# A change to a kernel

A Trainium2 kernel in raw Bass. Each change is traced through the code before it is run; then its result is given, and at the end why.

## The inputs

From the reference program:

~~~python
D_MODEL = 1024
BATCH = 1
SEQ = 256
DEPTH = 2
CHUNK = 64
N_A_LAYERS = max(1, DEPTH // 2)
N_B_LAYERS = DEPTH - N_A_LAYERS
N_HEADS = 16
HEAD_DIM = D_MODEL // N_HEADS
Q_BLOCK = 128
CONV_K = 31
N_EXPERTS = 16
N_GROUPS = 4
EXPERTS_PER_GROUP = N_EXPERTS // N_GROUPS
TOP_K = 2
D_EXPERT = D_MODEL
MOE_BLOCK = 256
ALPHA = (2.0 * DEPTH) ** 0.25
BETA = (8.0 * DEPTH) ** -0.25
LN_EPS = 1e-5
kernel_name = "yoco_conformer_fox_grouped_moe_deepnorm"
_drawn_inputs = setup_inputs
def setup_inputs(seed: int = 0) -> dict:
    key = jax.random.key(seed)
    ks = jax.random.split(key, 32)
    D, H, F, E = D_MODEL, N_HEADS, D_EXPERT, N_EXPERTS
    f32 = jnp.float32
    def nrm(i, shape, scale):
        return jax.random.normal(ks[i], shape, f32) * scale
    w_kvf = jnp.concatenate([
        nrm(20, (D, D), D ** -0.5),
        nrm(21, (D, D), BETA * D ** -0.5),
        nrm(22, (D, H), 0.1 * D ** -0.5)], axis=1)
    return {
        "x": nrm(0, (BATCH, SEQ, D), 1.0),
        "c": nrm(1, (BATCH, D), 1.0),
        "w_ada": nrm(2, (DEPTH, D, 6 * D), 0.1 * D ** -0.5),
        "b_ada": nrm(3, (DEPTH, 6 * D), 0.01),
        "ln_mix_g": 1.0 + nrm(4, (DEPTH, D), 0.02),
        "ln_mix_b": nrm(5, (DEPTH, D), 0.02),
        "ln_ffn_g": 1.0 + nrm(6, (DEPTH, D), 0.02),
        "ln_ffn_b": nrm(7, (DEPTH, D), 0.02),
        "w_pw1": nrm(8, (N_A_LAYERS, D, 2 * D), D ** -0.5),
        "b_pw1": nrm(9, (N_A_LAYERS, 2 * D), 0.01),
        "w_dw": nrm(10, (N_A_LAYERS, CONV_K, 1, D), CONV_K ** -0.5),
        "b_dw": nrm(11, (N_A_LAYERS, D), 0.01),
        "conv_ln_g": 1.0 + nrm(12, (N_A_LAYERS, D), 0.02),
        "conv_ln_b": nrm(13, (N_A_LAYERS, D), 0.02),
        "w_pw2": nrm(14, (N_A_LAYERS, D, D), BETA * D ** -0.5),
        "b_pw2": nrm(15, (N_A_LAYERS, D), 0.01),
        "w_ada_kv": nrm(16, (D, 2 * D), 0.1 * D ** -0.5),
        "b_ada_kv": nrm(17, (2 * D,), 0.01),
        "w_kvf": w_kvf,
        "b_f": 1.0 + 4.0 * jax.random.uniform(ks[23], (H,), f32),
        "w_q": nrm(24, (N_B_LAYERS, D, D), D ** -0.5),
        "w_o": nrm(25, (N_B_LAYERS, D, D), BETA * D ** -0.5),
        "router_w": nrm(26, (D, E), D ** -0.5),
        "router_b": nrm(27, (E,), 0.01),
        "w_gate": nrm(28, (DEPTH, E, D, F), D ** -0.5),
        "w_up": nrm(29, (DEPTH, E, D, F), D ** -0.5),
        "w_down": nrm(30, (DEPTH, E, F, D), BETA * F ** -0.5),
    }
def setup_inputs(seed=0):
    import zlib
    import numpy as np
    out = dict(_drawn_inputs(seed))
    spreads = {}
    factors = {'b_pw1': 3.617, 'conv_ln_g': 3.615, 'b_ada_kv': 4.046}
    for name, (base, spread) in spreads.items():
        noise = np.random.default_rng([zlib.crc32(name.encode()), seed]).standard_normal(out[name].shape)
        drawn = base * np.exp(spread * noise) if base else spread * noise
        out[name] = __import__('jax').numpy.asarray(drawn.astype(out[name].dtype))
    for name, factor in factors.items():
        out[name] = (out[name] * factor).astype(out[name].dtype)
    return out
~~~

## The kernel

This version passes the check below. Parts that the changes do not touch are left out, as marked.

~~~python
import collections
import math
from contextlib import ExitStack
import concourse.bass as bass
from concourse import mybir
F32 = mybir.dt.float32
I32 = mybir.dt.int32
ALU = mybir.AluOpType
ACT = mybir.ActivationFunctionType
AX = mybir.AxisListType
P = 128
BANK = 512
SMALL = 32
LARGE = 64
# ... lines 15 to 17 left out
def trunk_kernel(nc, x, c, w_ada, b_ada, ln_mix_g, ln_mix_b, ln_ffn_g, ln_ffn_b,
# ... lines 19 to 21 left out
    DEPTH, E, D, F = w_gate.shape
    SEQ = x.shape[1]
# ... lines 24 to 26 left out
    GROUPS, PER = 4, 4
    TT = SEQ // P
    KD = D // P
# ... lines 30 to 39 left out
    ADA_G = 4
# ... lines 41 to 45 left out
    L_ADAKV = L_PW2 + 2
    L_ADA1_G0 = L_ADAKV + ADA_G
# ... lines 48 to 80 left out
    wide_ada = [[w_ada[l, :, g * 2048:(g + 1) * 2048].rearrange("(p j k) f -> j p k f", j=ADA_G, k=2)
                 for g in range(3)] for l in range(DEPTH)]
    wide_kv = w_ada_kv.rearrange("(p j k) f -> j p k f", j=ADA_G, k=2)
# ... lines 84 to 94 left out
    with ctx:
        def sb(name, shape, dt=F32):
            return ctx.enter_context(nc.sbuf_tensor(name, shape, dt))
        def sem(name):
            return ctx.enter_context(nc.semaphore(name))
# ... lines 100 to 103 left out
        hs = sb("hs", [P, TT, D])
        work = sb("work", [P, 7168 + KD * SEQ])
        hT = work[:, 7168:7168 + KD * SEQ].rearrange("p (k t) -> p k t", k=KD)
        modv = [sb(f"modv{l}", [P, 3, BANK]) for l in range(DEPTH)]
        modkv = sb("modkv", [P, 1, BANK])
        lnrows = sb("lnrows", [P, D])
# ... lines 110 to 116 stand in the diff
        ident = sb("ident", [P, P])
        before = sb("before", [P, P])
        upto = sb("upto", [P, P])
        ones = sb("ones", [P, P])
        ones_d = sb("ones_d", [P, P])
        lane = sb("lane", [P, 32])
# ... lines 123 to 145 stand in the diff
        at = [0]
        def part(n, **kw):
            a = work[:, at[0]:at[0] + n]
            at[0] += n
            return a.rearrange(kw["to"], **{k: v for k, v in kw.items() if k != "to"}) if kw else a
        Xg = part(BANK)
        XT = part(KH * P, to="p (k c) -> p k c", k=KH)
        hh = part(BANK)
        hhT = part(KH * P)
        yb = part(BANK)
        G = part(TT * LARGE, to="p (t s) -> p t s", t=TT)
        GW = part(TT * P, to="p (t c) -> p t c", t=TT)
        GWT = part(SEQ)
        assert at[0] <= 7168 + KD * SEQ - EXTRA * KH * D
        spare = work[:, 7168 + KD * SEQ - KH * D:7168 + KD * SEQ]
# ... lines 161 to 164 left out
        brow = part(D)
# ... lines 166 to 176 left out
        hflat = hs[:, :, :].rearrange("p t d -> p (t d)")
# ... lines 178 to 181 left out
        PS = ctx.enter_context(nc.psum_tensor("PS", [P, 8, BANK], F32))
        B_GATE, B_UP, B_Y, B_M = 4, 5, 6, 7
# ... lines 184 to 187 left out
        consts = sem("consts")
# ... lines 189 to 192 left out
        later_in = sem("later_in")
# ... lines 194 to 210 left out
        ada_added = sem("ada_added")
# ... lines 212 to 223 left out
        var_done = sem("var_done")
        csd_ready = sem("csd_ready")
        cnorm_ready = sem("cnorm_ready")
        z_ready = sem("z_ready")
        y_ready = sem("y_ready")
# ... lines 229 to 234 stand in the diff
        sel_ready = sem("sel_ready")
        pos_done = sem("pos_done")
        routed = sem("routed")
        G_built = sem("G_built")
        GW_built = sem("GW_built")
# ... lines 240 to 253 left out
        GWT_copied = sem("GWT_copied")
        down_done = sem("down_done")
        yb_copied = sem("yb_copied")
# ... lines 257 to 285 left out
                     ("conv", (3, 4), (22, 2), 9), ("conv", (4,), (11,), 20))
        SHIFTS = 7
        def shifted(n):
            tile = hT[:, :, :].rearrange("p k t -> p (k t)")
            return tile[:, (n % SHIFTS) * SHIFTED:(n % SHIFTS + 1) * SHIFTED]
# ... lines 291 to 299 stand in the diff
        block = ctx.enter_context(nc.Block())
        @block.sync
        def _(sp):
            def load(index, source):
                if index in opens:
# ... lines 305 to 312 left out
                sp.dma_start(slot(index).rearrange("p (k f) -> p k f", k=source.shape[1]),
                             source).then_inc(landed[home[index]], 16)
            def load_wide(index, w):
                for j in range(ADA_G):
# ... lines 317 to 320 left out
            def load_experts(index, l):
                for e in range(E):
                    for m, (w, h) in enumerate(((gate_h, 0), (up_h, 0), (gate_h, 1), (up_h, 1),
                                                (down_h, 0), (down_h, 1))):
                        load(index + 6 * e + m, w[l * E + e, h])
# ... lines 326 to 332 left out
            load_wide(L_ADA1_G0, wide_ada[1][0])
# ... lines 334 to 342 left out
        def _(pool):
            pool.memset(modv[0][:, :, :], 0.0).then_inc(mods_zeroed, 1)
            pool.memset(modv[1][:, :, :], 0.0).then_inc(mods_zeroed, 1)
            pool.memset(modkv[:, :, :], 0.0).then_inc(mods_zeroed, 1)
            pool.memset(ident[:, :], 0.0).then_inc(consts, 1)
            pool.memset(before[:, :], 1.0).then_inc(consts, 1)
            pool.memset(upto[:, :], 1.0).then_inc(consts, 1)
            pool.memset(cmask[:, :], 0.0).then_inc(consts, 1)
            pool.memset(ones[:, :], 1.0).then_inc(consts, 1)
            pool.memset(ones_d[:, :], 1.0 / D).then_inc(consts, 1)
            pool.memset(plus1[:, :], 1.0).then_inc(consts, 1)
# ... lines 354 to 363 stand in the diff
                               pattern=[[1, P]], channel_multiplier=-1).then_inc(consts, 1)
            pool.affine_select(out=upto[:, :], in_=upto[:, :], compare_op=ALU.is_ge, fill=0.0, base=0,
                               pattern=[[1, P]], channel_multiplier=-1).then_inc(consts, 1)
            pool.affine_select(out=cmask[:, :], in_=cmask[:, :], compare_op=ALU.is_ge, fill=MASKED, base=0,
                               pattern=[[-1, P]], channel_multiplier=1).then_inc(consts, 1)
            pool.tensor_copy(slot1[:, :], slot1i).then_inc(consts, 1)
            pool.wait_ge(consts, CONSTS - 6)
            pool.memset(plus1[0:64, 0:1], 0.0).then_inc(consts, 1)
            pool.wait_ge(consts, CONSTS - 5)
            pool.memset(plus1[64:P, 1:2], 0.0).then_inc(consts, 1)
            pool.wait_ge(consts, CONSTS - 4)
            for s in range(4):
                pool.tensor_copy(lane[32 * s:32 * s + 32, :], ident[32 * s:32 * s + 32, 32 * s:32 * s + 32]).then_inc(consts, 1)
            pool.wait_ge(consts, CONSTS)
            for h in range(2):
                pool.dma_start(rw[:, KH * h:KH * (h + 1), :],
                              router_w[HALF * h:HALF * (h + 1), :].rearrange("(p k) e -> p k e", p=P)).then_inc(router_in, 16)
            pool.dma_start(rbias[:, :], router_b.rearrange("(o e) -> o e", o=1).to_broadcast([P, E])).then_inc(router_in, 16)
# ... lines 382 to 387 left out
            for i, f in enumerate(CONV_PE):
                if i >= 2:
                    pool.wait_ge(shift_used, 4 * (i - 1))
                for q in range(4):
                    last = pool.tensor_tensor(stacks(i)[:, q], lane[:, :].unsqueeze(1).to_broadcast([P, FOURS, 32]),
                                              taps4[:, q, f, :].unsqueeze(2).to_broadcast([P, FOURS, 32]), ALU.mult)
# ... lines 394 to 396 left out
            def free_tiles(l):
                pool.wait_ge(routed, l + 1)
                with pool.Fori(0, E) as e:
                    blocks = pool.value_load(blocks_i[0:1, bass.ds(e, 1)], min_val=1, max_val=SEQ // SMALL)
# ... lines 401 to 410 left out
        def _(act):
# ... lines 412 to 418 left out
            load_bias(modv[0], b_ada[0], 3, mod0_in)
            for r, w in ((0, w_dw[0, :, 0, :]), (ROW_BA, b_pw1.rearrange("o (r d) -> (o r) d", r=2)), (ROW_BDW, b_dw),
                         (ROW_LNG, conv_ln_g), (ROW_LNB, conv_ln_b)):
                act.dma_start(colrows[r:r + w.shape[0], :], w).then_inc(colrows_in, 16)
            act.wait_ge(c_in, 16)
# ... lines 424 to 430 stand in the diff
            def copy_hT():
                for b in (0, 2):
                    act.wait_ge(h_turned, 4 * turned[0] + b + 1)
                    act.activation(hT[:, 2 * b:2 * b + 2, :], PS[:, b, :].rearrange("p (k t) -> p k t", k=2),
# ... lines 435 to 437 left out
            def layer_norm_root():
                act.wait_ge(y_ready, norms[0] // TT + 1)
                for t in range(TT):
                    act.activation(hs[:, t, :], PS[:, 2 * t:2 * t + 2, :].rearrange("p b n -> p (b n)"),
# ... lines 442 to 446 left out
            def moe(l):
                act.wait_ge(lmax_ready, l + 1)
                act.activation(r_ex[:, :, :], r_ex[:, :, :], ACT.Exp).then_inc(lexp_ready, 1)
                def take_x(n):
                    act.wait_ge(X_summed, n + l)
                    act.activation(Xg, PS[:, X_BANK, :], ACT.Copy).then_inc(X_copied, 1)
                def large():
                    n = act.snap(n_act) + 1
                    act.wait_ge(gate_done, n)
                    act.activation(hh, PS[:, GATE_BANK, :], ACT.Silu).then_inc(sil_ready, 1)
                    take_x(n + 1)
# ... lines 458 to 460 left out
                    act.activation(yb, PS[:, DOWN_BANK, :], ACT.Copy).then_inc(yb_copied, 1)
                    act.reg_add(n_act, n_act, 1)
                def small():
                    n = act.snap(n_act) + 1
                    act.wait_ge(gate_up_done, n)
                    act.activation(hh[64:P, :], PS[0:64, GATE_BANK, :], ACT.Silu).then_inc(sil_ready, 1)
                    take_x(n + 1)
                    act.wait_ge(hh_turned, n)
                    act.activation(hhT[:, 0:KH * LARGE], PS[:, HT_BANK, 0:KH * LARGE], ACT.Copy).then_inc(hhT_copied, 1)
# ... lines 470 to 477 stand in the diff
                        with act.Fori(0, blocks // 2):
                            large()
                    with act.If(blocks % 2 > 0):
                        small()
            n_act = ctx.enter_context(act.register("blocks_act"))
            act.reg_mov(n_act, 0)
# ... lines 484 to 527 left out
            act.activation(fe[0:HEADS, :], fe[0:HEADS, :], ACT.Ln, bias=ones[0:HEADS, 0:1]).then_inc(fln_ready, 1)
            copy_hT()
            for b in range(4):
                act.wait_ge(q_done, 1)
                act.activation(QT[:, 2 * b:2 * b + 2, :], PS[:, 4 + b, :].rearrange("p (k t) -> p k t", k=2),
                               ACT.Copy, scale=float(HD) ** -0.5).then_inc(q_copied, 1)
# ... lines 534 to 539 left out
            def take_o(h):
                act.wait_ge(o_done, h + 1)
                r = HD * (h % 2)
                act.activation(hT[r:r + HD, h // 2, :], PS[r:r + HD, h % 2, 0:SEQ], ACT.Copy).then_inc(o_copied, 1)
# ... lines 544 to 557 left out
        def _(pe):
# ... lines 559 to 563 left out
            def behind(ins):
                if owed[0]:
                    ins.then_inc(half_free, owed[0])
                    owed[0] = 0
            def ada_load(index, j, bank):
                arrived(index + j)
                for kk in range(2):
                    k = 2 * j + kk
                    for q in range(4):
                        last = pe.matmul(PS[32 * q:32 * q + 32, bank, :], crep[:, k, :],
                                         quarter(index + j, kk, 2)[:, q * BANK:(q + 1) * BANK],
                                         start=(k == 0), stop=(k == KD - 1), tile_position=(0, 32 * q))
                        if kk == q == 0:
                            behind(last)
                if j < ADA_G - 1:
                    last.then_inc(half_free, 1)
                else:
                    last.then_inc(ada_done, 1)
                    owed[0] = 1
            def ada(index, bank):
                for j in range(ADA_G):
                    ada_load(index, j, bank)
# ... lines 586 to 616 left out
            def project(index, banks, done=None, chunk_ready=None):
                for h in range(2):
                    arrived(index + h)
                    for kk in range(KH):
# ... lines 621 to 623 left out
                        for t in range(TT):
                            for q in range(2):
                                last = pe.matmul(PS[:, banks + 2 * t + q, :], hT[:, k, t * P:(t + 1) * P],
                                                 quarter(index + h, kk, KH)[:, q * BANK:(q + 1) * BANK],
                                                 start=(k == 0), stop=(k == KD - 1 and done is not None))
                                if k == t == q == 0:
                                    behind(last)
# ... lines 631 to 635 left out
            def project_T(index, banks, done):
                for h in range(2):
                    arrived(index + h)
                    for kk in range(KH):
                        k = KH * h + kk
                        for f in range(KD):
                            last = pe.matmul(PS[:, banks + f // 2, (f % 2) * SEQ:(f % 2 + 1) * SEQ],
                                             quarter(index + h, kk, KH)[:, f * P:(f + 1) * P], hT[:, k, :],
                                             start=(k == 0 and f % 2 == 0), stop=(k == KD - 1),
                                             skip_group_check=True)
                            if k == f == 0:
                                behind(last)
# ... lines 648 to 651 left out
            def norm_spreads(l, which, ada_index=None):
                spread_mod(modv[l], (2, 5)[which])
                if ada_index is not None:
                    pe.wait_ge(y_read, TT * (2 * l + which + 1))
                    ada(ada_index, 0)
                pe.wait_ge(rows_in[l], ROWS)
# ... lines 658 to 690 stand in the diff
                        for h in range(2):
                            last = pe.matmul(PS[LARGE * h:LARGE * (h + 1), X_BANK, :], G[:, t, :],
                                             hs[:, t, h * HALF:(h + 1) * HALF], start=(t == 0), stop=(t == TT - 1),
                                             tile_position=(0, LARGE * h), skip_group_check=True)
                    last.then_inc(X_summed, 1)
                def turn_x(n):
                    pe.wait_ge(X_copied, n + l)
                    for kk in range(KH):
                        last = pe.transpose(PS[:, X_BANK, kk * P:(kk + 1) * P], Xg[:, kk * P:(kk + 1) * P], ident[:, :])
                    last.then_inc(X_turned, 1)
                def turn_gw(n):
                    pe.wait_ge(GW_built, n)
                    for t in range(TT):
                        last = pe.transpose(PS[:, GWT_BANK, t * P:(t + 1) * P], GW[:, t, :], ident[:, :])
                    last.then_inc(GW_turned, 1)
                def combine(n):
                    pe.wait_ge(yb_copied, n + l + 1)
                    pe.wait_ge(GWT_copied, n + l + 1)
                    for t in range(TT):
                        for h in range(2):
                            pe.matmul(PS[:, 2 * t + h, :], GWT[LARGE * h:LARGE * (h + 1), t * P:(t + 1) * P],
                                      yb[LARGE * h:LARGE * (h + 1), :], start=False, stop=False,
                                      skip_group_check=True)
                def columns(tile, k, half):
                    return quarter(tile, k, KH)[:, half * BANK:(half + 1) * BANK]
                def large(load):
                    n = pe.snap(n_pe) + 1
                    def product(tile, h, bank, signal):
                        arrived(tile)
                        for kk in range(KH):
                            for half in range(2):
                                last = pe.matmul(PS[LARGE * half:LARGE * (half + 1), bank, :],
                                                 XT[:, kk, LARGE * h:LARGE * (h + 1)], columns(tile, kk, half),
                                                 start=(h == 0 and kk == 0), stop=(h == 1 and kk == KH - 1),
                                                 tile_position=(0, LARGE * half), skip_group_check=True)
# ... lines 726 to 742 left out
                    for h in range(2):
                        arrived(load + 4 + h)
                        for kk in range(KH):
                            for half in range(2):
                                last = pe.matmul(PS[LARGE * half:LARGE * (half + 1), DOWN_BANK, :],
# ... lines 748 to 750 left out
                                                 tile_position=(0, LARGE * half), skip_group_check=True)
                        last.then_inc((half_down, down_done)[h], 1)
                    pe.wait_ge(GWT_copied, n + l + 1)
                    pe.reg_add(n_pe, n_pe, 1)
                def small(load):
                    n = pe.snap(n_pe) + 1
                    pe.wait_ge(XT_copied, n + l)
                    for h in range(2):
                        arrived(load + 2 * h)
                        arrived(load + 2 * h + 1)
                        for kk in range(KH):
                            for strip in range(4):
                                last = pe.matmul(PS[SMALL * strip:SMALL * (strip + 1), GATE_BANK, :],
                                                 XT[:, kk, LARGE * h:LARGE * h + SMALL],
                                                 columns(load + 2 * h + strip // 2, kk, strip % 2),
                                                 start=(h == 0 and kk == 0), stop=(h == 1 and kk == KH - 1),
                                                 tile_position=(0, SMALL * strip), skip_group_check=True)
                                if h == 1 and kk == strip == 0:
# ... lines 769 to 775 left out
                    for cc in range(KH):
                        last = pe.transpose(PS[:, HT_BANK, cc * LARGE:(cc + 1) * LARGE],
                                            hh[64:P, :].rearrange("s (p k) -> s k p", k=KH)[:, cc, :], ident[64:P, 64:P])
# ... lines 779 to 781 left out
                    for h in range(2):
                        arrived(load + 4 + h)
                        for kk in range(KH):
                            for half in range(2):
                                strip = 2 * half + kk % 2
                                last = pe.matmul(PS[SMALL * strip:SMALL * (strip + 1), DOWN_BANK, :],
                                                 hhT[:, kk * LARGE + SMALL * h:kk * LARGE + SMALL * (h + 1)],
                                                 columns(load + 4 + h, kk, half),
                                                 start=(h == 0 and kk < 2), stop=(h == 1 and kk >= KH - 2),
                                                 tile_position=(0, SMALL * strip), skip_group_check=True)
# ... lines 792 to 801 stand in the diff
                        with pe.Fori(0, blocks // 2):
                            large(index + 6 * e)
                    with pe.If(blocks % 2 > 0):
                        small(index + 6 * e)
# ... lines 806 to 813 stand in the diff
            pe.wait_ge(consts, CONSTS)
            pe.wait_ge(c_spread, 1)
            ada_load(L_ADA0_G0, 0, 0)
            ada_load(L_ADA0_G0, 1, 0)
            pe.wait_ge(colrows_in, COLROWS)
            for k in range(KD):
                last = pe.transpose(PS[:, B_Y, k * 40:k * 40 + NROWS], colrows[0:NROWS, k * P:(k + 1) * P],
                                    ident[0:NROWS, 0:NROWS])
            last.then_inc(cols_turned, 1)
            pe.wait_ge(cols_copied, 1)
            for q in range(4):
                for s in range(4):
                    of_shift = colv[:, :, s:TAPS:4]
                    last = pe.matmul(PS[32 * s:32 * s + 32, 1, 64 * q:64 * (q + 1)].rearrange("p (k m) -> p k m", k=KD)[:, :, 0:of_shift.shape[2]],
                                     ident[:, 32 * q:32 * q + 32], of_shift, start=True, stop=True,
                                     tile_position=(0, 32 * s), skip_group_check=True)
            last.then_inc(taps_spread, 1)
            ada_load(L_ADA0_G0, 2, 0)
            ada_load(L_ADA0_G0, 3, 0)
            pe.wait_ge(ada_added, 1)
            spread_mod(modv[0], 1)
            spread_mod(modv[0], 0)
            pe.wait_ge(taps_copied, 3)
            turn_h()
            for f in range(KD):
                for g in range(2):
                    for j in range(4):
                        if f == g == 0:
                            arrived(L_PW1 + j)
                        for kk in range(2):
                            k = 2 * j + kk
                            last = pe.matmul(PS[:, f, g * SEQ:(g + 1) * SEQ],
                                             quarter(L_PW1 + j, kk, 2)[:, g * D + f * P:g * D + (f + 1) * P],
                                             hT[:, k, :], start=(k == 0), stop=(k == KD - 1), skip_group_check=True)
# ... lines 848 to 853 left out
            def shift_u(i):
                f = CONV_PE[i]
                pe.wait_ge(u_ready, f + 1)
                for q in range(4):
# ... lines 858 to 860 left out
                    for s in range(4):
                        last = pe.matmul(PS[32 * s:32 * s + 32, 1 + n % 3, 0:SHIFTED], ident[:, 32 * q:32 * q + 32],
                                         U[:, f, s:s + SHIFTED], start=True, stop=True, tile_position=(0, 32 * s),
                                         skip_group_check=True)
                    last.then_inc(u_shifted, 1)
            def conv_fours(i):
# ... lines 867 to 869 left out
                for m in range(FOURS):
                    for q in range(4):
                        last = pe.matmul(PS[32 * q:32 * q + 32, f, 0:SEQ], stacks(i)[:, q, m, :],
                                         shifted(4 * i + q)[:, 4 * m:4 * m + SEQ], start=(m == 0), stop=(m == FOURS - 1),
                                         tile_position=(0, 32 * q), skip_group_check=True)
# ... lines 875 to 881 left out
            for k in range(KD):
# ... lines 883 to 885 left out
                if k == 0:
                    behind(last)
# ... lines 888 to 893 left out
            ada(L_ADA0_G2, 6)
            pe.wait_ge(ada_added, 2)
            pe.wait_ge(later_in, LATER)
            pe.wait_ge(router_in, ROUTER)
# ... lines 898 to 904 stand in the diff
            norm_spreads(0, 0, L_ADAKV)
            pe.wait_ge(ada_added, 4)
            spread_mod(modv[0], 4)
            spread_mod(modv[0], 3)
# ... lines 909 to 913 left out
            pe.wait_ge(ada_added, 6)
            turn_h()
            spread_mod(modv[1], 1)
            spread_mod(modv[1], 0)
# ... lines 918 to 921 left out
            for k in range(KD):
                last = pe.matmul(PS[0:HEADS, 0, 0:SEQ], wf[:, k, :], hT[:, k, :], start=(k == 0), stop=(k == KD - 1))
                if k == 0:
                    behind(last)
# ... lines 926 to 931 left out
            for t in range(TT):
                last = pe.transpose(PS[:, 0, t * HEADS:(t + 1) * HEADS], fl[0:HEADS, t * P:(t + 1) * P],
                                    ident[0:HEADS, 0:HEADS])
                if t == 0:
                    behind(last)
# ... lines 937 to 946 left out
            def scores(h):
# ... lines 948 to 951 left out
                for t in range(TT):
# ... lines 953 to 955 left out
                    pe.matmul(PS[:, b, o:o + n], one_h, nfc[0:HEADS, 0:n], start=False, stop=False,
                              skip_group_check=True)
                    last = pe.matmul(PS[:, b, o + n - P:o + n], ident[:, :], cmask[:, :], start=False, stop=True,
                                     skip_group_check=True)
# ... lines 960 to 987 left out
            pe.wait_ge(ada_added, 7)
# ... lines 989 to 995 left out
        def _(dve):
            chain = [0]
            def link(ins):
                chain[0] += 1
                ins.then_inc(dchain, 1)
                dve.wait_ge(dchain, chain[0])
# ... lines 1002 to 1008 left out
            def add_ada(tile, g, bank):
                adas[0] += 1
                dve.wait_ge(ada_done, adas[0])
                dve.scalar_tensor_tensor(out=tile[:, g, :], in0=tile[:, g, :], scalar=plus1[:, g:g + 1],
                                         in1=PS[:, bank, :], op0=ALU.add, op1=ALU.add).then_inc(ada_added, 1)
# ... lines 1014 to 1029 left out
            def modulate():
# ... lines 1031 to 1040 left out
                for t in range(TT):
                    dve.tensor_tensor(chunks(t), chunks(t), by_chunk(row), ALU.add).then_inc(h_ready, 1)
# ... lines 1043 to 1046 left out
            def close_sublayer(ada_next=None, done=None):
                ys[0] += 1
                row = spread_banks()
                for t in range(TT):
                    dve.wait_ge(y_read, 2 * (ys[0] - 1) + t + 1)
                    last = dve.tensor_tensor(hs[:, t, :], hs[:, t, :], row, ALU.mult)
                last.then_inc(spread_used, 1)
                dve.wait_ge(spread_used, spreads[0])
                for t in range(TT):
                    last = dve.scalar_tensor_tensor(out=xs[:, t, :], in0=xs[:, t, :], scalar=ALPHA, in1=hs[:, t, :],
                                                    op0=ALU.mult, op1=ALU.add)
                link(last)
                for t in range(TT):
                    for q in range(2):
                        last = dve.bn_stats(stats[:, t, q, :], xs[:, t, q * BANK:(q + 1) * BANK])
                link(last)
# ... lines 1063 to 1066 left out
                link(dve.reciprocal(rstd[:, :], rstd[:, :]))
                for t in range(TT):
                    last = dve.tensor_scalar(xs[:, t, :], xs[:, t, :], mv[:, t, 0:1], rstd[:, t:t + 1],
                                             ALU.subtract, ALU.mult)
                link(last)
                if ada_next is not None:
# ... lines 1073 to 1085 stand in the diff
                dve.tensor_tensor(r_ex[:, :, :], r_p[:, :, :], r_s[:, :].unsqueeze(2).to_broadcast([P, TT, E]),
                                  ALU.subtract).then_inc(lmax_ready, 1)
                dve.wait_ge(lexp_ready, l + 1)
                link(dve.tensor_reduce(r_s[:, :], r_ex[:, :, :], AX.X, ALU.add))
                link(dve.reciprocal(r_s[:, :], r_s[:, :]))
                link(dve.tensor_tensor(r_p[:, :, :], r_ex[:, :, :], r_s[:, :].unsqueeze(2).to_broadcast([P, TT, E]), ALU.mult))
# ... lines 1092 to 1106 stand in the diff
                link(dve.reciprocal(r_s[:, :], r_s[:, :]))
                link(dve.tensor_tensor(r_wn[:, :, 0:E], r_w[:, :, :], r_s[:, :].unsqueeze(2).to_broadcast([P, TT, E]), ALU.mult))
                dve.wait_ge(pos_done, l + 1)
                dve.wait_ge(sel_ready, l + 1)
# ... lines 1111 to 1117 stand in the diff
                                       limits.unsqueeze(1).to_broadcast([1, E, NB]), ALU.is_gt))
                link(dve.tensor_reduce(r_n[:, :], r_over[:, :, :], AX.X, ALU.add))
# ... lines 1120 to 1133 stand in the diff
                        last = dve.tensor_scalar(GW[:, t, :].rearrange("p (r s) -> p r s", s=n), slots,
                                                 r_pos[:, t, bass.ds(e, 1)], r_wn[:, t, bass.ds(e, 1)],
                                                 ALU.is_equal, ALU.mult)
                    last.then_inc(GW_built, 1)
                def take_xT(n):
                    dve.wait_ge(X_turned, n + l)
                    dve.tensor_copy(XT.rearrange("p k c -> p (k c)"), PS[:, X_BANK, :]).then_inc(XT_copied, 1)
                def take_weights(n):
                    dve.wait_ge(GW_turned, n)
                    dve.tensor_copy(GWT, PS[:, GWT_BANK, 0:SEQ]).then_inc(GWT_copied, 1)
                def large(e, start, next_e, next_start):
                    n = dve.snap(n_dve) + 1
                    build_GW(e, start, LARGE)
                    build_G(next_e, next_start)
                    dve.wait_ge(gate_up_done, n)
                    dve.wait_ge(sil_ready, n)
                    dve.tensor_tensor(hh, hh, PS[:, UP_BANK, :], ALU.mult).then_inc(hh_ready, 1)
# ... lines 1151 to 1153 left out
                def small(e, start):
                    n = dve.snap(n_dve) + 1
                    build_GW(e, start, SMALL)
                    build_G(e + 1, 0)
                    dve.wait_ge(sil_ready, n)
                    dve.tensor_tensor(hh[64:P, :], hh[64:P, :], PS[64:P, GATE_BANK, :], ALU.mult).then_inc(hh_ready, 1)
# ... lines 1160 to 1170 stand in the diff
                    with dve.If(blocks > 1):
                        with dve.Fori(0, blocks // 2) as j:
                            dve.reg_add(more, blocks - 2 * j, -2)
                            dve.reg_mov(more, blocks - 2 * j - 2)
                            dve.reg_alu(more, more, 1, ALU.min)
                            more_in = dve.snap(more, min_val=0, max_val=1)
                            large(e, j * LARGE, e + 1 - more_in, (j + 1) * LARGE * more_in)
                    with dve.If(blocks % 2 > 0):
                        small(e, (blocks // 2) * LARGE)
# ... lines 1180 to 1183 left out
            link(dve.memset(U[:, :, PAD + SEQ:PAD + SEQ + 1], 0.0))
            dve.wait_ge(consts, CONSTS)
            dve.wait_ge(c_acted, 1)
            dve.tensor_copy(crep[:, :, :], cact[:, :].unsqueeze(2).to_broadcast([P, KD, 32])).then_inc(c_spread, 1)
            dve.wait_ge(cols_turned, 1)
            dve.tensor_copy(colv[:, :, :], PS[:, B_Y, 0:KD * 40].rearrange("p (k r) -> p k r", r=40)[:, :, 0:NROWS]).then_inc(cols_copied, 1)
# ... lines 1190 to 1195 left out
            add_ada(modv[0], 0, 0)
# ... lines 1197 to 1201 left out
            for step, f, *taps in DVE_STEPS:
                if step == "u":
                    dve.wait_ge(sig_ready, f + 1)
                    dve.scalar_tensor_tensor(out=U[:, f, PAD:PAD + SEQ], in0=PS[:, f, 0:SEQ],
                                             scalar=colv[:, f, ROW_BA:ROW_BA + 1], in1=SG[:, f % 2, :],
                                             op0=ALU.add, op1=ALU.mult).then_inc(u_ready, 1)
# ... lines 1208 to 1210 left out
                for i in range(count):
                    for fc, j0 in zip(f, first):
# ... lines 1213 to 1217 left out
                        else:
                            dve.wait_ge(dchain, tap_done[fc])
                            ins = dve.scalar_tensor_tensor(out=CV[:, fc, :], in0=U[:, fc, j:j + SEQ],
# ... lines 1221 to 1229 left out
            dve.wait_ge(later_in, LATER)
# ... lines 1231 to 1233 left out
            for k in range(KD):
                dve.tensor_tensor(CV[:, k, :], CV[:, k, :], PS[:, 4, 0:SEQ], ALU.subtract).then_inc(cen_ready, 1)
# ... lines 1236 to 1238 left out
            for k in range(KD):
                dve.tensor_tensor(CV[:, k, :], CV[:, k, :], crstd, ALU.mult).then_inc(cnorm_ready, 1)
# ... lines 1241 to 1249 left out
            for t in range(TT):
                for q in range(2):
                    dve.wait_ge(v_done, 1)
                    dve.tensor_copy(V[:, t, q * BANK:(q + 1) * BANK], PS[:, 4 + 2 * t + q, :]).then_inc(v_copied, 1)
# ... lines 1254 to 1258 left out
            dve.scalar_tensor_tensor(out=fl[0:HEADS, :], in0=fz[0:HEADS, :], scalar=0.0, in1=fe[0:HEADS, :],
                                     op0=ALU.min, op1=ALU.subtract).then_inc(logf_ready, 1)
# ... lines 1261 to 1267 left out
            def row_max(h):
# ... lines 1269 to 1273 left out
                dve.tensor_tensor(nmax[:, :, h], fq[:, :, h], rmax[:, :, h], ALU.subtract).then_inc(nmax_ready, 1)
            def normalise(h):
# ... lines 1276 to 1278 left out
                dve.tensor_scalar(PR[:, h % 3, P:3 * P], PR[:, h % 3, P:3 * P], rinv[:, 1, h:h + 1], None,
                                  ALU.mult).then_inc(p_ready, 1)
# ... lines 1281 to 1300 left out
def kernel(**inputs):
# ... lines 1302 to 1311 left out
    shape = arrays["in_x_dram"].shape
# ... lines 1313 to 1316 left out
~~~

## The check

Each version is built for the chip and then run in the instruction-level simulator with its race detector on. The run must end, and the outputs must be finite and agree with the reference within bounds. A version can fail by a data race, a semaphore race, a deadlock, NaN or inf, wrong values, a read of memory that it has not written, or a refusal by the build. The simulator fills memory that was never written with NaN and refuses most reads of bytes that still belong to an earlier tile.

## Change 1, to the kernel above

~~~diff
--- before.py
+++ after.py
@@ -110,7 +110,7 @@
         colv = sb("colv", [P, KD, NROWS])
         cact = sb("cact", [P, KD])
         crep = sb("crep", [P, KD, 32])
-        rw = sb("rw", [P, KD, E])
+        rw = sb("rw", [P, KD + 1, E])
         rbias = sb("rbias", [P, E])
         wf = sb("wf", [P, KD, HEADS])
         bf = sb("bf", [HEADS, 1])
@@ -123,23 +123,25 @@
         slot1 = sb("slot1", [P, SMALL + SEQ + LARGE])
         cmask = sb("cmask", [P, P])
         plus1 = sb("plus1", [P, 3])
-        later = sb("later", [P, 2 * GROUPS, PER])
+        nlater = sb("nlater", [P, 2 * GROUPS, PER])
+        order = sb("order", [P, PER, 2 * PER])
         eps = sb("eps", [P, 1])
         stats = sb("stats", [P, TT, 2, 6])
         mv = sb("mv", [P, TT, 2])
         rstd = sb("rstd", [P, TT])
         r_ex = sb("r_ex", [P, TT, E])
         r_p = sb("r_p", [P, TT, E])
-        r_c = sb("r_c", [P, 2 * GROUPS, PER])
-        r_rk = sb("r_rk", [P, 2 * GROUPS, PER])
         r_sel = sb("r_sel", [P, TT, E])
         r_gs = sb("r_gs", [P, TT, GROUPS])
         r_gc = sb("r_gc", [P, TT, GROUPS])
-        r_gr = sb("r_gr", [P, TT, GROUPS])
         r_w = sb("r_w", [P, TT, E])
         r_pos = sb("r_pos", [P, TT, E + 1])
         r_wn = sb("r_wn", [P, TT, E + 1])
         r_s = sb("r_s", [P, TT])
+        r_part = work[:, 3400:3400 + SEQ]
+        r_ge = work[:, 3656:3656 + 2 * GROUPS * PER * PER].rearrange("p (g i j) -> p g i j", i=PER, j=PER)
+        r_cmp = work[:, 3784:3784 + 4 * GROUPS * PER * PER].rearrange("p (g i j) -> p g i j", i=PER, j=2 * PER)
+        r_ahead = work[:, 4040:4040 + 2 * GROUPS * PER].rearrange("p (g i) -> p g i", i=PER)
         r_over = work[0:1, 4900:4900 + E * (SEQ // SMALL)].rearrange("o (e m) -> o e m", e=E)
         r_n = sb("r_n", [1, E])
         blocks_i = sb("blocks_i", [1, E], I32)
@@ -229,6 +231,8 @@
         y_read = sem("y_read")
         ln_var = sem("ln_var")
         ln_sd = sem("ln_sd")
+        parts_done = sem("parts_done")
+        parts_copied = sem("parts_copied")
         logits_done = sem("logits_done")
         lmax_ready = sem("lmax_ready")
         lexp_ready = sem("lexp_ready")
@@ -291,9 +295,9 @@
         def stacks(i):
             tile = hs[:, :, :].rearrange("p t d -> p (t d)")
             return tile[:, (i % 2) * D:(i % 2 + 1) * D].rearrange("p (g m c) -> p g m c", g=4, c=32)
-        CONSTS = 21
+        CONSTS = 22
         COLROWS = 16 * 5
-        LATER = 16 * 9
+        LATER = 16 * 12
         ROUTER = 16 * 6
         ROWS = 16 * 4
         SPREADS0 = 10
@@ -354,10 +358,16 @@
             pool.memset(eps[:, :], LN_EPS).then_inc(consts, 1)
             slot1i = hflat[:, 0:SMALL + SEQ + LARGE].bitcast(I32)
             pool.iota(slot1i, [[1, SMALL + SEQ + LARGE]], base=1 - SMALL, channel_multiplier=0).then_inc(consts, 1)
+            pool.memset(rw[:, KD, :], 0.0).then_inc(consts, 1)
             for v in range(PER):
-                last = pool.memset(later[:, :, v:v + 1], float(PER - 1 - v))
+                pool.memset(nlater[:, :, v:v + 1], float(v - (PER - 1)))
+                pool.memset(order[:, v, v:PER + 1 + v], 0.0)
+                if v > 0:
+                    pool.memset(order[:, v, 0:v], 1.0)
+                if v < PER - 1:
+                    last = pool.memset(order[:, v, PER + 1 + v:2 * PER], -1.0)
             last.then_inc(consts, 1)
-            pool.wait_ge(consts, 10)
+            pool.wait_ge(consts, 11)
             pool.affine_select(out=ident[:, :], in_=ident[:, :], compare_op=ALU.not_equal, fill=1.0, base=0,
                                pattern=[[1, P]], channel_multiplier=-1).then_inc(consts, 1)
             pool.affine_select(out=before[:, :], in_=before[:, :], compare_op=ALU.is_gt, fill=0.0, base=0,
@@ -424,7 +434,8 @@
             act.activation(cact[:, :], cact[:, :], ACT.Silu).then_inc(c_acted, 1)
             load_bias(modv[1], b_ada[1], 3, later_in)
             load_bias(modkv, b_ada_kv, 1, later_in)
-            act.dma_start(brow[0:1, :], b_pw2).then_inc(later_in, 16)
+            for q in range(4):
+                act.dma_start(brow[32 * q:32 * q + 1, :], b_pw2).then_inc(later_in, 16)
             for r, w in enumerate((ln_mix_g, ln_mix_b, ln_ffn_g, ln_ffn_b)):
                 act.dma_start(lnrows[32 * r:32 * r + 1, :], w[0:1, :]).then_inc(rows_in[0], 16)
             turned = [0]
@@ -470,8 +481,8 @@
                     act.wait_ge(down_done, n)
                     act.activation(yb, PS[:, DOWN_BANK, :], ACT.Copy).then_inc(yb_copied, 1)
                     act.reg_add(n_act, n_act, 1)
+                take_x(act.snap(n_act) + 1)
                 act.wait_ge(routed, l + 1)
-                take_x(act.snap(n_act) + 1)
                 with act.Fori(0, E) as e:
                     blocks = act.value_load(blocks_i[0:1, bass.ds(e, 1)], min_val=1, max_val=SEQ // SMALL)
                     with act.If(blocks > 1):
@@ -658,33 +669,31 @@
                 spread_ln(2 * which)
                 spread_ln(2 * which + 1)
             def moe(index, l):
+                weights = rw[:, :, :].rearrange("p k e -> p (k e)")
+                for r in range(2):
+                    for strip in range(4):
+                        k = 2 * strip + r
+                        last = pe.matmul(PS[32 * strip:32 * strip + 32, B_GATE, 0:SEQ], weights[:, k * E:k * E + 32],
+                                         hT[:, k, :], start=(r == 0), stop=(r == 1),
+                                         tile_position=(0, 32 * strip), skip_group_check=True)
+                last.then_inc(parts_done, 1)
+                for b in range(4):
+                    behind(pe.matmul(PS[:, b, :], ident[32 * b:32 * b + 1, 32 * b + 1:32 * b + 2].to_broadcast([1, P]),
+                                     hs[32 * b:32 * b + 1, 0, 0:BANK], start=True, stop=False, skip_group_check=True))
+                pe.wait_ge(parts_copied, l + 1)
                 for t in range(TT):
-                    for k in range(KD):
-                        last = pe.matmul(PS[:, B_GATE, t * E:(t + 1) * E], hT[:, k, t * P:(t + 1) * P],
-                                         rw[:, k, :], start=(k == 0), stop=(k == KD - 1))
+                    last = pe.matmul(PS[:, B_M, t * E:(t + 1) * E], r_part[:, t * P:(t + 1) * P], lane[:, 0:E],
+                                     start=True, stop=True)
                 last.then_inc(logits_done, 1)
-                def zero_sums():
-                    for b in range(4):
-                        behind(pe.matmul(PS[:, b, :], ident[0:1, 1:2].to_broadcast([1, P]), hs[0:1, 0, 0:BANK],
-                                         start=True, stop=False, skip_group_check=True))
-                if l > 0:
-                    zero_sums()
                 if l == 0:
-                    for j in range(ADA_G // 2):
-                        ada_load(L_ADA1_G0, j, B_Y)
+                    ada(L_ADA1_G0, B_GATE)
                 pe.wait_ge(sel_ready, l + 1)
                 pe.matmul(PS[:, B_UP, 0:E], before[:, :], r_sel[:, 0, :], start=True, stop=True)
                 pe.matmul(PS[:, B_UP, E:2 * E], ones[:, :], r_sel[:, 0, :], start=True, stop=False)
                 pe.matmul(PS[:, B_UP, E:2 * E], before[:, :], r_sel[:, 1, :], start=False, stop=True)
-                pe.matmul(PS[0:1, B_M, 0:E], ones[:, 0:1], r_sel[:, 0, :], start=True, stop=False)
-                pe.matmul(PS[0:1, B_M, 0:E], ones[:, 0:1], r_sel[:, 1, :], start=False,
+                pe.matmul(PS[0:1, B_UP, 4 * E:5 * E], ones[:, 0:1], r_sel[:, 0, :], start=True, stop=False)
+                pe.matmul(PS[0:1, B_UP, 4 * E:5 * E], ones[:, 0:1], r_sel[:, 1, :], start=False,
                           stop=True).then_inc(pos_done, 1)
-                if l == 0:
-                    for j in range(ADA_G // 2, ADA_G):
-                        ada_load(L_ADA1_G0, j, B_Y)
-                if l == 0:
-                    zero_sums()
-                    pe.wait_ge(ada_added, 5)
                 def sum_x(n):
                     pe.wait_ge(G_built, n + l)
                     for t in range(TT):
@@ -792,10 +801,12 @@
                         last.then_inc((half_down, down_done)[h], 1)
                     pe.wait_ge(GWT_copied, n + l + 1)
                     pe.reg_add(n_pe, n_pe, 1)
-                pe.wait_ge(routed, l + 1)
                 first = pe.snap(n_pe) + 1
                 sum_x(first)
                 turn_x(first)
+                if l == 0:
+                    pe.wait_ge(ada_added, 5)
+                pe.wait_ge(routed, l + 1)
                 for e in range(E):
                     blocks = pe.value_load(blocks_i[0:1, e:e + 1], min_val=1, max_val=SEQ // SMALL)
                     with pe.If(blocks > 1):
@@ -806,8 +817,8 @@
                 combine(pe.snap(n_pe))
                 pe.wait_ge(XT_copied, pe.snap(n_pe) + (l + 1))
                 for b in range(4):
-                    last = pe.matmul(PS[:, b, 0:1], ident[0:1, 1:2].to_broadcast([1, P]), hs[0:1, 0, 0:1],
-                                     start=False, stop=True, skip_group_check=True)
+                    last = pe.matmul(PS[:, b, 0:1], ident[32 * b:32 * b + 1, 32 * b + 1:32 * b + 2].to_broadcast([1, P]),
+                                     hs[32 * b:32 * b + 1, 0, 0:1], start=False, stop=True, skip_group_check=True)
                 last.then_inc(y_ready, 1)
             n_pe = ctx.enter_context(pe.register("blocks_pe"))
             pe.reg_mov(n_pe, 0)
@@ -898,7 +909,8 @@
             project(L_PW2, 0, chunk_ready=z_ready)
             for t in range(TT):
                 for q in range(2):
-                    last = pe.matmul(PS[:, 2 * t + q, :], ones[0:1, :], brow[0:1, q * BANK:(q + 1) * BANK],
+                    r = 32 * (2 * t + q)
+                    last = pe.matmul(PS[:, 2 * t + q, :], ones[r:r + 1, :], brow[r:r + 1, q * BANK:(q + 1) * BANK],
                                      start=False, stop=True)
             last.then_inc(y_ready, 1)
             pe.wait_ge(ada_added, 3)
@@ -1073,13 +1085,24 @@
                     add_ada(*ada_next, 0)
                 with_row(xs, xs, ALU.mult)
                 with_row(xs, xs, ALU.add, done)
-            def ranks(rank, compared, values, n):
-                for d in range(1, n):
-                    link(dve.tensor_tensor(compared[:, :, 0:n - d], values[:, :, 0:n - d], values[:, :, d:n], ALU.is_ge))
-                    link(dve.tensor_tensor(rank[:, :, d:n], rank[:, :, d:n], compared[:, :, 0:n - d], ALU.add))
-                    link(dve.tensor_tensor(rank[:, :, 0:n - d], rank[:, :, 0:n - d], compared[:, :, 0:n - d], ALU.subtract))
+            def is_among(sel, values, ahead, most, n):
+                g = values.shape[1]
+                ge, cmp = r_ge[:, 0:g], r_cmp[:, 0:g]
+                link(dve.tensor_tensor(ge, values.unsqueeze(2).to_broadcast([P, g, n, n]),
+                                       values.unsqueeze(3).to_broadcast([P, g, n, n]), ALU.is_ge))
+                dve.tensor_tensor(cmp[:, :, :, 0:n], ge, order[:, :, 0:n].unsqueeze(1).to_broadcast([P, g, n, n]), ALU.mult)
+                link(dve.tensor_tensor(cmp[:, :, :, n:2 * n], ge.rearrange("p g i j -> p g j i"),
+                                       order[:, :, n:2 * n].unsqueeze(1).to_broadcast([P, g, n, n]), ALU.mult))
+                link(dve.tensor_reduce(ahead, cmp, AX.X, ALU.add))
+                link(dve.scalar_tensor_tensor(out=sel, in0=ahead, scalar=-float(most), in1=nlater[:, 0:g, :],
+                                              op0=ALU.add, op1=ALU.is_lt))
             def moe(l):
-                lg = PS[:, B_GATE, 0:TT * E].rearrange("p (t e) -> p t e", t=TT)
+                lg = PS[:, B_M, 0:TT * E].rearrange("p (t e) -> p t e", t=TT)
+                dve.wait_ge(parts_done, l + 1)
+                dve.tensor_copy(r_part, PS[:, B_GATE, 0:SEQ]).then_inc(parts_copied, 1)
+                dve.memset(yb, 0.0).then_inc(yb_copied, 1)
+                dve.memset(GWT, 0.0).then_inc(GWT_copied, 1)
+                link(dve.memset(r_pos[:, :, E:E + 1], 0.0))
                 dve.wait_ge(logits_done, l + 1)
                 link(dve.tensor_tensor(r_p[:, :, :], lg, rbias[:, :].unsqueeze(1).to_broadcast([P, TT, E]), ALU.add))
                 link(dve.tensor_reduce(r_s[:, :], r_p[:, :, :], AX.X, ALU.max))
@@ -1092,15 +1115,11 @@
                 pg = r_p[:, :, :].rearrange("p t (g i) -> p (t g) i", g=GROUPS)
                 selg = r_sel[:, :, :].rearrange("p t (g i) -> p (t g) i", g=GROUPS)
                 wg = r_w[:, :, :].rearrange("p t (g i) -> p (t g) i", g=GROUPS)
-                link(dve.tensor_copy(r_rk[:, :, :], later[:, :, :]))
-                ranks(r_rk, r_c, pg, PER)
-                link(dve.tensor_scalar(selg, r_rk[:, :, :], 2.0, None, ALU.is_lt))
+                is_among(selg, pg, r_ahead, 2, PER)
                 link(dve.tensor_tensor(wg, pg, selg, ALU.mult))
                 link(dve.tensor_reduce(r_gs[:, :, :].rearrange("p t g -> p (t g)"), wg, AX.X, ALU.add))
-                link(dve.tensor_copy(r_gr[:, :, :], later[:, 0:TT, :]))
-                ranks(r_gr, r_gc, r_gs, GROUPS)
-                link(dve.tensor_scalar(r_gs[:, :, :], r_gr[:, :, :], 1.0, None, ALU.is_lt))
-                gb = r_gs[:, :, :].rearrange("p t g -> p (t g)").unsqueeze(2).to_broadcast([P, 2 * GROUPS, PER])
+                is_among(r_gc[:, :, :], r_gs[:, :, :], r_ahead[:, 0:TT, :], 1, GROUPS)
+                gb = r_gc[:, :, :].rearrange("p t g -> p (t g)").unsqueeze(2).to_broadcast([P, 2 * GROUPS, PER])
                 dve.tensor_tensor(selg, selg, gb, ALU.mult).then_inc(sel_ready, 1)
                 link(dve.tensor_tensor(wg, wg, gb, ALU.mult))
                 link(dve.tensor_reduce(r_s[:, :], r_w[:, :, :], AX.X, ALU.add))
@@ -1111,7 +1130,15 @@
                 link(dve.scalar_tensor_tensor(out=r_pos[:, :, 0:E],
                                               in0=PS[:, B_UP, 0:TT * E].rearrange("p (t e) -> p t e", t=TT),
                                               scalar=1.0, in1=r_sel[:, :, :], op0=ALU.add, op1=ALU.mult))
-                cnt = PS[0:1, B_M, 0:E]
+                def slots_of(start, n):
+                    return slot1[:, bass.ds(start + SMALL, n)]
+                def build_G(e, start):
+                    for t in range(TT):
+                        last = dve.tensor_scalar(G[:, t, :], slots_of(start, LARGE), r_pos[:, t, bass.ds(e, 1)], None,
+                                                 ALU.is_equal)
+                    last.then_inc(G_built, 1)
+                build_G(0, 0)
+                cnt = PS[0:1, B_UP, 4 * E:5 * E]
                 NB = SEQ // SMALL
                 limits = slot1[0:1, SMALL - 1:SMALL - 1 + SEQ].rearrange("o (m s) -> o m s", s=SMALL)[:, :, 0]
                 link(dve.tensor_tensor(r_over[:, :, :], cnt.unsqueeze(2).to_broadcast([1, E, NB]),
@@ -1120,14 +1147,7 @@
                 link(dve.tensor_scalar(blocks_i[:, :], r_n[:, :], 1.0, None, ALU.max))
                 dve.sem_inc(routed, 1)
                 if l == 0:
-                    add_ada(modv[1], 0, B_Y)
-                def slots_of(start, n):
-                    return slot1[:, bass.ds(start + SMALL, n)]
-                def build_G(e, start):
-                    for t in range(TT):
-                        last = dve.tensor_scalar(G[:, t, :], slots_of(start, LARGE), r_pos[:, t, bass.ds(e, 1)], None,
-                                                 ALU.is_equal)
-                    last.then_inc(G_built, 1)
+                    add_ada(modv[1], 0, B_GATE)
                 def build_GW(e, start, n):
                     slots = slots_of(start, n).unsqueeze(1).to_broadcast([P, P // n, n])
                     for t in range(TT):
@@ -1160,11 +1180,7 @@
                     take_weights(n)
                     take_xT(n + 1)
                     dve.reg_add(n_dve, n_dve, 1)
-                dve.memset(yb, 0.0).then_inc(yb_copied, 1)
-                dve.memset(GWT, 0.0).then_inc(GWT_copied, 1)
-                link(dve.memset(r_pos[:, :, E:E + 1], 0.0))
                 dve.wait_ge(routed, l + 1)
-                build_G(0, 0)
                 take_xT(dve.snap(n_dve) + 1)
                 with dve.Fori(0, E) as e:
                     blocks = dve.value_load(blocks_i[0:1, bass.ds(e, 1)], min_val=1, max_val=SEQ // SMALL)
~~~

### Trace

1. The diff, in order.
- `rw` gains a ninth row; `later` becomes `nlater`; `order` is new. `r_c`, `r_rk` and `r_gr` go; `r_part`, `r_ge`, `r_cmp` and `r_ahead` are views of `work`, columns 3400 to 4072.
- Semaphores `parts_done` and `parts_copied` are new; `CONSTS` is 22 and `LATER` is 16*12.
- Pool: new memsets, and the wait becomes 11. ACT: `brow` is loaded on rows 0, 32, 64, 96, and `take_x` precedes `routed`.
- PE: logits in two stages (B_GATE, then B_M), zero sums early on four row tiles, `ada` into B_GATE, counts into B_UP 64:80, `sum_x`/`turn_x` before `routed`. The final zero matmuls and the `b_pw2` matmuls change rows.
- DVE: `is_among` replaces `ranks`; the memsets of `yb`, `GWT` and `r_pos` and `build_G(0, 0)` move earlier.

2. Pool counts. Seven memsets through `plus1`, then `eps` 8, iota 9, `rw` 10, the loop's `last` 11: `wait_ge(consts, 11)` fits. Four affine selects give 15 and the `slot1` copy 16 = CONSTS-6. Then come 17 = CONSTS-5, 18 = CONSTS-4, and four lanes reach 22. `last` stays at v=2, so v=3's three memsets follow it without a signal. Are they covered for DVE? DVE waits for 22, whose later increments come from Pool instructions issued after them. Each Q7 core works through its own share in turn, and an instruction's completion needs all eight cores (the Trainium skill, GPSIMD Engine Reference). Completion of a later one therefore covers v=3.

3. Router, first stage. For r=0, strip=0, k=0 the weights are columns 0:32; for the last, r=1, strip=3, k=7, columns 112:144, exactly 9*16. Columns 128:144 are zeroed by Pool, and PE waits for CONSTS and ROUTER. Each strip writes its own quadrant of bank 4, start at r=0 and stop at r=1. The skill's PSUM page makes clearing per bank and quadrant, so strips do not clear one another. Rows 0..15 of a strip hold logits of k, rows 16..31 finite values for k+1.

4. Second stage. DVE waits `parts_done`, copies all 128 rows, and PE waits `parts_copied`. `lane[:, 0:E]` is the 32-row identity of each strip cut to 16 columns, so rows 16..31 meet zeros and the four strips add up to [128 tokens, 16]. B_M receives t=0 at 0:16 and t=1 at 16:32, and `lg` reads 0:32 there after `logits_done`. The values match the old sum.

5. Rank arithmetic. `ge[i, j]` is v_j >= v_i. `order[i, 0:4]` is 1 for j<i. The transposed half is v_i >= v_j with -1 at positions 5+i..7, that is j>i. For i=0 the -1s are 5:8; for i=2, 7:8; for i=3 none, and zeros run 3:8. Thus ahead + (3-i) is the old rank, and `ahead - most < i - 3` is rank < most. Ties go to the earlier index as before. Sizes: 8*4*4=128 and 8*4*8=256 match the views; the group call takes g=2. Operands have three free dimensions. The unlinked product goes before a linked one on DVE's strict FIFO. `r_gs` is only read, and `gb` uses `r_gc`.

6. Space in `work`. The parts end at 512*5+128+256+256=3200. New views span 3400..4072, `r_over` starts at 4900, and the assertion keeps the parts below the extra slot. Could earlier users still hold 3400..4072 or `yb`/`GWT`? DVE writes only after `parts_done`, whose matmuls read `hT`, itself built after the closed sublayer. PE's older reads are complete by then. Each `r_*` view is written before it is read.

7. Counts and blocks. `PS[0:1, B_UP, 4*E:5*E]` starts after the two earlier B_UP groups have finished, so its clearing of bits harms no open sum. DVE reads positions and counts after `pos_done`. Block products into B_UP come only after `routed`, raised after the linked count chain.

8. Early `sum_x`. `G_built` rises after `r_pos` is computed; PE then writes X_BANK before `routed`. Could X_BANK be B_UP, where `cnt` is still being read, or B_GATE, where the ada sum waits for `add_ada`? Its definition is left out. The printed code vacates B_M of counts and B_Y of the ada sum. Logits in B_M are read by the first linked add, well before `sel_ready`. No printed line shows a clash.

9. Early ada. PE writes B_GATE after `parts_copied`; DVE's `add_ada` reads it after `ada_done`, and PE waits `ada_added` 5 before any expert product. `sum_x` and `turn_x` need neither. ACT's `take_x` waits `X_summed`, which needs G, which needs neither `routed` nor ACT beyond `lexp_ready`. No cycle.

10. Owed release. `ada` ends with `owed[0] = 1`. Before, the zero sums followed and posted it; now they precede. Does `sp` stall? The next printed `behind` is after the expert loop. Lines 305 to 312 and 401 to 410, which decide how expert tiles wait and are released, are left out. A cumulative count also raised by expert releases would cost one slot of lookahead; a count that only PE raises would stop. This stays open.

11. Zero sums for l=0 are now early. Banks 0..3 had their readers before: `hT` copies precede the logits, and `ada_added` 4 precedes the spreads. `ident[32b, 32b+1]` is 0, and `hs` is finite and stable. Each row tile goes to its own bank. The closing matmul for b=2 uses row 64 on bank 2, after `combine` used rows 0..63 there, but a one-row matmul and a 64-row one are not of one tiling mode.

12. `brow`. Three more DMAs of 16 raise `later_in` from 144 to 192 = 16*12. PE waits LATER before reading rows 0, 32, 64, 96, and `ones` is 1 everywhere. One one-row addend per bank follows the full-height products, so the bias is added once per bank.

13. Memset signals. `yb_copied` and `GWT_copied` still get one memset increment per layer, so n+l+1 is unchanged. In layer 1 the memsets follow `parts_done`, behind layer 0's `combine`.

14. Weighing. The arithmetic, counts and printed orderings hold. The riskiest new access is `sum_x` before `routed`; `G_built` rises after `r_pos`, and no printed line shows a clash. The owed release of step 10 is the remaining doubt, a possible hang. The forecast is a pass.

Verdict before the run: it passes the check (chance of passing: 75 in 100).

### Result

The version deadlocked.

~~~text
DeadlockException: Deadlock detected!
simulate(): machine quiescent with 43 timeline(s) still parked — deadlock:
  core 0 I-112: parked on SemWait { wait: SyncWait { sync_type: semaphore, id: 109, ant_name: Some("half_free"), wait_mode: sem_ge_imm, wait_value: Some(26), wait_reg: None }, receive_overhead_ns: 0 }
  core 0 I-2093: parked on SemWait { wait: SyncWait { sync_type: semaphore, id: 101, ant_name: Some("landed1"), wait_mode: sem_ge_imm, wait_value: Some(80), wait_reg: None }, receive_overhead_ns: 29 }
  core 0 I-609: parked on SemWait { wait: SyncWait { sync_type: semaphore, id: 170, ant_name: Some("half_done"), wait_mode: sem_ge_reg, wait_value: None, wait_reg: Some("Pool_passes_pool") }, receive_overhead_ns: 8 }
[cut]
~~~

## Trying a fix

Step 10 found it: `ada(L_ADA1_G0, B_GATE)` leaves `owed[0] = 1` after the early zero sums. The first parked line waits for `half_free` 26; likely that unposted increment holds back the tile awaited as `landed1` 80. The first position product must carry it.

~~~diff
--- before.py
+++ after.py
@@ -689,5 +689,5 @@
                     ada(L_ADA1_G0, B_GATE)
                 pe.wait_ge(sel_ready, l + 1)
-                pe.matmul(PS[:, B_UP, 0:E], before[:, :], r_sel[:, 0, :], start=True, stop=True)
+                behind(pe.matmul(PS[:, B_UP, 0:E], before[:, :], r_sel[:, 0, :], start=True, stop=True))
                 pe.matmul(PS[:, B_UP, E:2 * E], ones[:, :], r_sel[:, 0, :], start=True, stop=False)
                 pe.matmul(PS[:, B_UP, E:2 * E], before[:, :], r_sel[:, 1, :], start=False, stop=True)
~~~

The product follows the last ada matmul on PE and precedes `pos_done`, hence `routed` and any release by Pool. Its only prerequisite, `sel_ready`, needs no expert tile, so no new cycle appears. In layer 1 `owed[0]` is already zero and the call adds nothing. The count is as before the change. What remains is a fault hidden by the deadlock, mainly a bank clash of the early `sum_x`, whose bank constant is left out. Chance of passing: 87 in 100.

The patched version passed the check.

The passing run confirms that the increment carried by the first position product was the one missing. The patch cures the fault: it posts the release where PE still issues freely, and keeps the early zero sums and the ada in one piece. The tile's release now waits for `sel_ready`. The link from `half_free` to the `landed1` tile remains a guess at left-out lines, and the patched version was not run on a chip.

## Why change 1 failed

The rule comes from the code: the last load of an `ada` raises no `half_free`. Its `else` branch signals `ada_done` and sets `owed[0] = 1`, and only a later `behind(...)` posts the release. Before the change, layer 0 called `zero_sums()` after the second half of the ada, and its first `behind` paid the debt. A chip would be harmed too: no instruction left able to run supplies the increment, so the semaphore waits hang there as well. That was not run on hardware.

The trace in hindsight. Step 10 found the place and left it undecided, on the idea that other releases might make up the count. Step 14 called it the remaining doubt, a possible hang, and still forecast a pass.

The printed code supports more. `behind` is the only printed path for an owed release, and the old order had one directly after the layer 0 ada. Until a later `behind` posts the owed increment, an absolute count stays one short of what the old order supplied, however many others arrive. The expert loop needs new tiles before PE can reach a later `behind`. The exact `sp` waits are not printed, so the awaited value could not be derived, but the missing increment could.

Step 9's "No cycle" was too broad: it followed G, `routed` and ACT, but not the supply of weight tiles through `half_free` and `landed`. Step 14's statement that the counts hold needed the `half_free` count as well, which lacked an increment at that point. The patched version passed with that increment restored and nothing else altered.

To carry over. When a change reorders matmuls around a load whose release is deferred, as with `owed` and `behind`, check that a `behind` call still follows the last deferring load before PE needs a tile that depends on that release.
